# A change to a kernel

A Trainium2 kernel in raw Bass. Each change is traced through the code before it is run; then its result is given, and at the end why.

## The inputs

From the reference program:

~~~python
D_MODEL = 1024
BATCH = 1
SEQ = 512
DEPTH = 2
N_MIXERS = 2
EPS = 1e-6
NEG = -1e30
BIG = 1e9
ROPE_THETA = 500000.0
NSA_HEADS = 16
NSA_KV_GROUPS = 2
NSA_HEADS_PER_GROUP = NSA_HEADS // NSA_KV_GROUPS
HEAD_DIM = D_MODEL // NSA_HEADS
ROT_DIM = HEAD_DIM // 4
CMP_BLOCK = 32
CMP_STRIDE = 16
CMP_HIDDEN = 256
SEL_BLOCK = 64
SEL_TOPN = 8
WINDOW = 512
NSA_Q_BLOCK = 64
NSA_BRANCHES = 3
NSA_Q_COLS = NSA_HEADS * HEAD_DIM
NSA_KV_COLS = NSA_KV_GROUPS * HEAD_DIM
NSA_GATE_COLS = NSA_BRANCHES * NSA_HEADS
NSA_IN_COLS = NSA_Q_COLS + 2 * NSA_BRANCHES * NSA_KV_COLS + NSA_GATE_COLS
MLSTM_HEADS = 4
MLSTM_V_DIM = D_MODEL // MLSTM_HEADS
MLSTM_QK_DIM = MLSTM_V_DIM // 2
MLSTM_CHUNK = 64
GATE_SOFTCAP = 15.0
MLSTM_IN_COLS = 2 * MLSTM_HEADS * MLSTM_QK_DIM + 2 * MLSTM_HEADS * MLSTM_V_DIM + 2 * MLSTM_HEADS
N_EXPERTS = 32
N_GROUPS = 4
EXPERTS_PER_GROUP = N_EXPERTS // N_GROUPS
TOP_K = 2
D_EXPERT = 512
MOE_BLOCK = 128
~~~

The reference program's inputs, by name, type and shape:

~~~text
x: float32 [1, 512, 1024]
c: float32 [1, 1024]
ada_w: float32 [2, 1024, 6144]
ada_b: float32 [2, 6144]
norm_mix_gain: float32 [2, 1024]
norm_ffn_gain: float32 [2, 1024]
nsa_w_in: float32 [1, 1024, 1840]
nsa_w_out: float32 [1, 1024, 1024]
nsa_q_gain: float32 [1, 64]
nsa_k_gain: float32 [1, 3, 64]
nsa_cmp_pe: float32 [1, 2, 32, 64]
nsa_cmp_w1: float32 [1, 2, 2048, 256]
nsa_cmp_b1: float32 [1, 2, 256]
nsa_cmp_w2: float32 [1, 2, 256, 64]
nsa_cmp_b2: float32 [1, 2, 64]
mlstm_w_in: float32 [1, 1024, 3080]
mlstm_b_igate: float32 [1, 4]
mlstm_b_fgate: float32 [1, 4]
mlstm_norm_gain: float32 [1, 4, 256]
mlstm_w_out: float32 [1, 1024, 1024]
router_w: float32 [1024, 32]
router_b: float32 [32]
moe_w_gate: float32 [2, 32, 1024, 512]
moe_w_up: float32 [2, 32, 1024, 512]
moe_w_down: float32 [2, 32, 512, 1024]
~~~

## The kernel

This version passes the check below. Parts that the changes do not touch are left out, as marked.

~~~python
from contextlib import ExitStack
import concourse.bass as bass
from concourse import mybir
F32 = mybir.dt.float32
I32 = mybir.dt.int32
ALU = mybir.AluOpType
ACT = mybir.ActivationFunctionType
AX = mybir.AxisListType.X
P = 128
SEQ, D = 512, 1024
NT, KD = SEQ // P, D // P
LAYERS = 2
# ... lines 13 to 29 left out
EXPERTS, EGROUPS, EPG, DE = 32, 4, 8, 512
# ... lines 31 to 35 left out
ADA_BLOCKS, ADA_W = 16, 384
assert ADA_BLOCKS * ADA_W == ADA_COLS
SH_M, SC_M, G_M, SH_F, SC_F, G_F = (D * i for i in range(6))
GRANT = 1
# ... lines 40 to 52 left out
SLOT = AREA // 2
UP, DOWN = KD * DE, 2 * KD * DE
# ... lines 55 to 87 left out
R_GATE = 2304
R_SLOTS = R_GATE + D
def build_trunk(nc, x, c, ada_w, ada_b, norm_mix_gain, norm_ffn_gain,
# ... lines 91 to 100 left out
    with ExitStack() as ctx:
# ... lines 102 to 105 left out
        xs = sb("xs", [P, NT, D])
# ... lines 107 to 110 left out
        ada_buf = sb("ada_buf", [P, KD, ADA_W])
# ... lines 112 to 124 left out
        ps = ctx.enter_context(nc.psum_tensor("ps", [P, 8, 512], F32))
        sems = {}
        def sem(name):
            if name not in sems:
                sems[name] = ctx.enter_context(nc.semaphore(name))
            return sems[name]
# ... lines 131 to 133 left out
        gain_tile = [hT[:, 0:D]] + 3 * [ada_buf[:, :, :].rearrange("p k n -> p (k n)")[:, 0:D]]
# ... lines 135 to 172 left out
        def moe_w(k):
            return small[:, 96 + 4 * k:100 + 4 * k]
# ... lines 175 to 188 left out
        zb = [hn[:, 2 * D + D * u:2 * D + D * u + D] for u in range(2)]
        z_in = [[v[:, D * (2 * u + k):D * (2 * u + k) + D] for k in range(2)] for v in (hn, area[:, DOWN:SLOT]) for u in range(2)]
        xbT = hT[:, 0:D].rearrange("p (k s) -> p k s", k=KD)
        hid, sig, hidT = hT[:, 1024:1536], hT[:, 1536:2048], hT[:, 2048:2560].rearrange("p (k s) -> p k s", k=4)
        ffn_gate = arena[:, R_GATE:R_GATE + D]
# ... lines 194 to 202 left out
        def _(sp):
            def ada_load(layer, buf, b_expr, which, used):
                cols = bass.ds(b_expr * ADA_W, ADA_W)
                sp.wait_ge(sem(f"ada_read_{which}"), used + GRANT)
# ... lines 207 to 209 left out
            def ada_pairs(first, n):
                with sp.Fori(first // 2, (first + n) // 2) as i:
                    ada_load(0, ada_buf[:, :, :], i * 2, "a", i)
                    ada_load(0, arena[:, 0:KD * ADA_W].rearrange("p (k n) -> p k n", k=KD), i * 2 + 1, "b", i)
            def expert_load(l, e_expr, u, before):
# ... lines 215 to 217 left out
                if before is not None:
                    sp.wait_ge(sem(f"gu_{l}"), before * 2 - 1)
                sp.dma_start(parts[0], gate_rows[:, row, :, :]).then_inc(sem(f"wg_{l}_{u}"), 16)
                if before is not None:
                    sp.wait_ge(sem(f"gu_{l}"), before * 2)
                sp.dma_start(parts[1], up_rows[:, row, :, :]).then_inc(sem(f"wu_{l}_{u}"), 16)
                if before is not None:
                    sp.wait_ge(sem(f"y_{l}"), before)
                sp.dma_start(parts[2], down_rows[:, row, :, :]).then_inc(sem(f"wd_{l}_{u}"), 16)
            def moe_loads(l):
# ... lines 228 to 238 left out
                if l == 0:
                    sp.wait_ge(sem("ffn_gate"), 1)
                with sp.Fori(1, EXPERTS // 2) as i:
                    if l == 0:
                        ada_load(1, ada_buf[:, :, :], i - 1, "next", i - 1)
                    for u in range(2):
                        expert_load(l, i * 2 + u, u, i * 2 + (u - 1))
                if l == 0:
                    ada_load(1, ada_buf[:, :, :], ADA_BLOCKS - 1, "next", ADA_BLOCKS - 1)
                    sp.wait_ge(sem("y_0"), EXPERTS - 1)
                    sp.dma_start(area[:, M_QK:M_V].rearrange("p (k n) -> p k n", k=KD), mlstm_rows[:, :, 0:qk]).then_inc(sem("w_qk"), 16)
                    sp.wait_ge(sem("ada_read_next"), ADA_BLOCKS + GRANT)
                    sp.dma_start(gain_tile[2], norm_mix_gain[1:2, :].to_broadcast([P, D])).then_inc(sem("norm_gain"), 16)
                sp.wait_ge(sem("route_ready"), l + 1)
                n_ov = sp.value_load(route[0:1, 0:1], min_val=0, max_val=OVERFLOW)
                with sp.If(n_ov > 0), sp.Fori(0, n_ov) as j:
                    e = sp.value_load(route[0:1, bass.ds(j + 1, 1)], min_val=0, max_val=EXPERTS - 1)
                    expert_load(l, e, 1, j + EXPERTS)
                sp.wait_ge(sem(f"y_{l}"), n_ov + EXPERTS)
                sp.wait_ge(sem("z_whole"), l + 1)
                rows = z_dram[l].rearrange("(k t p) d -> p k t d", k=2, p=P)
                for t in range(NT):
                    for k in range(2):
                        sp.dma_start(z_in[t][k], rows[:, k, t, :]).then_inc(sem(f"z_in_{t}"), 16)
# ... lines 263 to 267 left out
            sp.dma_start(xs[:, :, :], x_d).then_inc(sem("x_ready_0"), 16)
# ... lines 269 to 283 left out
            sp.wait_ge(sem("ada_read_a"), ADA_BLOCKS // 2 + GRANT)
# ... lines 285 to 294 left out
            for t in range(NT):
                sp.wait_ge(sem(f"z_in_{t}"), 32)
# ... lines 297 to 308 left out
            for t in range(NT):
                sp.wait_ge(sem("x_ready_4"), t + 1)
                sp.dma_start(out_d[:, t, :], xs[:, t, :]).then_inc(sem("out_stored"), 16)
            sp.wait_ge(sem("out_stored"), 16 * NT)
        @block.gpsimd
        def _(pool):
# ... lines 315 to 320 left out
            def settled():
                pool.sem_inc(sem("pool_settled"), 1)
            def norm_shift(n):
                shift = SH_F if n % 2 else SH_M
                for t in range(NT):
                    pool.wait_ge(sem("hn_scaled"), NT * n + t + 1)
                    pool.tensor_tensor(hnt[:, t, :], hnt[:, t, :], mods[:, shift:shift + D], ALU.add)\
                        .then_inc(sem("hn_ready"), 1)
            def gather(l, b_expr, u, transposed):
                src = slot_tok[:, bass.ds(b_expr, 1)]
                pool.wait_ge(sem(f"xb_used_{l}"), transposed)
                pool.tensor_copy(slot_cur[:, u:u + 1], src).then_inc(sem(f"slot_cur_{l}_{u}"), 1)
            def gather_go(l, u, nth, s=None):
                pool.wait_ge(sem(f"slot_cur_{l}_{u}"), nth)
                settled()
                pool.indirect_dma_start(xb[u], None, hf_dram[l], bass.IndirectOffsetOnAxis(ap=slot_cur[:, u:u + 1], axis=0),
                                        bounds_check=last_row, oob_is_err=False).then_inc(sem(s or f"xb_{l}_{u}"), 16)
            def store(l, b_expr, u, stored=None):
                pool.wait_ge(sem(f"zb_{l}"), b_expr + 1 + GRANT)
# ... lines 340 to 342 left out
                pool.indirect_dma_start(z_dram[l], bass.IndirectOffsetOnAxis(ap=row_cur[:, u:u + 1], axis=0), zb[u], None,
                                        bounds_check=last_z, oob_is_err=False).then_inc(sem(stored or f"z_stored_{l}_{u}"), 16)
            def moe_pool(l):
# ... lines 346 to 350 left out
                with pool.Fori(2, EXPERTS // 2) as i:
# ... lines 352 to 357 left out
                pool.wait_ge(sem("route_ready"), l + 1)
                n_ov = pool.value_load(route[0:1, 0:1], min_val=0, max_val=OVERFLOW)
                with pool.If(n_ov > 0), pool.Fori(0, n_ov) as j:
                    gather(l, j + EXPERTS, 0, j + EXPERTS)
                    gather_go(l, 0, j + EXPERTS // 2 + 1)
                    store(l, j + EXPERTS, 0, stored=f"z_stored_{l}_ov")
                    pool.wait_ge(sem(f"z_stored_{l}_ov"), j * 16 + 16)
                    settled()
                for u in range(2):
                    pool.wait_ge(sem(f"z_stored_{l}_{u}"), 16 * (EXPERTS // 2))
                pool.sem_inc(sem("z_whole"), 1)
# ... lines 369 to 381 left out
        def _(pe):
            def ada_sum(u, b):
                pe.wait_ge(sem("ada_acc"), b + 1)
                pe.wait_ge(sem("ada_mods"), b + GRANT)
# ... lines 386 to 421 left out
            def nsa_transposes(t):
                pe.wait_ge(sem("nrm_ready"), t + 1)
                pe.wait_ge(sem("ada_mods"), ADA_BLOCKS + GRANT)
# ... lines 425 to 536 left out
            def x_transposes(l, u, nth, b):
                pe.wait_ge(sem(f"xb_{l}_{u}"), nth * 16 + 16)
# ... lines 539 to 543 left out
            def gate_up(l, u, nth, b):
# ... lines 545 to 547 left out
                for m in range(2):
                    pe.wait_ge(sem(f"w{'gu'[m]}_{l}_{u}"), nth * 16 + 16)
# ... lines 550 to 558 left out
            def down(l, u, nth, b):
                pe.wait_ge(sem(f"wd_{l}_{u}"), nth * 16 + 16)
                pe.wait_ge(sem(f"hidT_{l}"), b + 1)
                pe.wait_ge(sem(f"zb_{l}"), b + GRANT)
# ... lines 563 to 566 left out
                ins.then_inc(sem(f"y_{l}"), 1)
            def moe(l):
# ... lines 569 to 573 left out
                def step(u, nth, b, prev_nth, next_nth):
                    gate_up(l, u, nth, b)
                    if next_nth is not None:
                        x_transposes(l, 1 - u, next_nth, b + 1)
                    down(l, 1 - u, prev_nth, b - 1)
                    hid_transposes(l, b)
                with pe.Fori(0, EXPERTS // 2 - 1) as i:
                    step(1, i, i * 2 + 1, i, i + 1)
                    if l == 0:
                        ada_sum(0, i + ADA_BLOCKS)
                    step(0, i + 1, i * 2 + 2, i, i + 1)
                last = EXPERTS - 1
                step(1, last // 2, last, last // 2, None)
                if l == 0:
                    ada_sum(0, 2 * ADA_BLOCKS - 1)
                down(l, 1, last // 2, last)
                pe.wait_ge(sem("route_ready"), l + 1)
                n_ov = pe.value_load(route[0:1, 0:1], min_val=0, max_val=OVERFLOW)
                with pe.If(n_ov > 0), pe.Fori(0, n_ov) as j:
# ... lines 593 to 686 left out
            pe.sem_inc(sem("ada_summed"), GRANT)
            pe.wait_ge(sem("filled"), ONES_SET)
            pe.wait_ge(sem("consts"), 16)
            with pe.Fori(0, 4) as i:
# ... lines 691 to 710 left out
                    cmp_transposes(t - 1)
            cmp_transposes(NT - 1)
            pe.wait_ge(sem("pcT_ready"), NT)
            pe.wait_ge(sem("cmp_act"), CMP_VALUES)
            pe.wait_ge(sem("ada_mods"), ADA_BLOCKS + GRANT)
            for n in range(len(units) + 3):
                if n < len(units):
                    scores(n)
                if 2 <= n < len(units) + 2:
                    prob_transposes(n - 2)
                if n >= 3:
                    weighted_values(n - 3)
            pe.wait_ge(sem("oT_ready"), NT * PAIRS)
            out_project(0)
            norm_transposes(1)
            moe(0)
            norm_transposes(2)
            mlstm_project()
            mlstm()
            out_project(1)
            norm_transposes(3)
            moe(1)
        @block.scalar
        def _(act):
            count = [0]
            def link(ins):
                count[0] += 1
                ins.then_inc(sem("act_chain"), 1)
                act.wait_ge(sem("act_chain"), count[0])
            def ada_take(b):
                act.wait_ge(sem("ada_summed"), b + 1 + GRANT)
                act.activation(mods[:, bass.ds(b * ADA_W, ADA_W)], ps[:, 7, 0:ADA_W], ACT.Copy).then_inc(sem("ada_mods"), 1)
# ... lines 743 to 751 stand in the diff
                                            accum_out=ssq[:, t:t + 1]))
                        act.activation(rstd[:, t:t + 1], ssq[:, t:t + 1], ACT.Sqrt, bias=eps, scale=1.0 / D)\
                           .then_inc(sem("norm_std"), 1)
                    if t >= TAKE_LAG:
                        norm_take(n, t - TAKE_LAG)
            def norm_take(n, t):
# ... lines 758 to 768 stand in the diff
                    act.wait_ge(sem("nsa_tr"), t - 1)
                act.wait_ge(sem("filled"), NSA_ZEROED)
                act.wait_ge(sem("proj0_ready"), 4 * t + g + 1)
                if g < 2:
                    ins = act.activation(nrm[u][:, 512 * g:512 * g + 512], ps[:, g, :], ACT.Copy)
                elif g == 2:
                    act.activation(kcv[u], ps[:, 2, 0:256], ACT.Copy)
                    act.activation(nrm[u][:, 1024:1152], ps[:, 2, 256:384], ACT.Copy)
                    ins = act.activation(vals[:, t, 0, :], ps[:, 2, 384:512], ACT.Copy)
                else:
                    act.activation(nrm[u][:, 1152:1280], ps[:, 3, 0:128], ACT.Copy)
                    act.activation(vals[:, t, 1, :], ps[:, 3, 128:256], ACT.Copy)
                    ins = act.activation(gates[:, t * 48:(t + 1) * 48], ps[:, 3, 256:304], ACT.Sigmoid)
                ins.then_inc(sem("proj0_taken"), 1)
            def nsa_std(t):
                act.wait_ge(sem("head_var"), t + 1)
                act.activation(head_rstd(t % 2), head_rstd(t % 2), ACT.Sqrt).then_inc(sem("head_std"), 1)
            def nsa_take_T(t):
                cols = slice(t * P, (t + 1) * P)
                act.wait_ge(sem("nsa_tr"), t + 1)
                act.activation(qT[:, 0:4, cols], ps[:, 4, :].rearrange("p (r s) -> p r s", r=4), ACT.Copy)
                src = ps[:, 7, 0:256].rearrange("p (a s) -> p a s", a=2)
                for g in range(2):
                    rows = slice(64 * g, 64 * g + 64)
                    act.activation(kcvT[0:64, :, g, t * P + 1:t * P + 1 + P], src[rows, :, :], ACT.Copy)
                    ins = act.activation(kcvT[64:128, :, g, t * P:t * P + P], src[rows, :, :], ACT.Copy)
                ins.then_inc(sem("qT_a"), 1)
            def compress():
                for a in range(2):
                    act.wait_ge(sem("cmp_pe"), a + 1)
                    act.activation(hid_c[:, a, :], ps[0:64, a, 0:CMP_HIDDEN], ACT.Gelu_apprx_tanh).then_inc(sem("cmp_act"), 1)
                act.wait_ge(sem("cmp_pe"), HIDDEN_T)
                act.activation(hidT_c, ps[:, 2, 0:256].rearrange("p (q c) -> p q c", q=4), ACT.Copy).then_inc(sem("cmp_act"), 1)
                act.wait_ge(sem("cmp_pe"), CMP_OUT)
                for g in range(2):
                    for j in range(4):
                        ins = act.activation(vcbd[32 * j:32 * j + 32, g, 64 * j:64 * j + 64], ps[32 * g:32 * g + 32, 4, 0:DH],
                                             ACT.Copy)
# ... lines 807 to 812 left out
            def cmp_take(t):
                act.wait_ge(sem("pc_tr"), t + 1)
                act.activation(pcT[:, t, :, :], ps[:, 4 + t % 2, :].rearrange("p (q n) -> p q n", q=4), ACT.Copy)\
                   .then_inc(sem("pcT_ready"), 1)
            units = [(t, h) for t in range(NT) for h in range(HEADS)]
            def attend():
                for n in range(len(units) + 3):
                    if 2 <= n < len(units) + 2:
                        m = n - 2
                        t, h = units[m]
                        act.wait_ge(sem("prob_tr"), m + 1)
                        if m >= 2:
                            act.wait_ge(sem("pv"), m - 1)
                        act.activation(probT[:, m % 2, :, 0:(t + 1) * P], ps[:, 4:6, 0:(t + 1) * P], ACT.Copy)\
                           .then_inc(sem("probT"), 1)
                    if n < len(units):
                        t, h = units[n]
                        act.wait_ge(sem("neg_max"), n + 1)
                        if n >= 3:
                            act.wait_ge(sem("prob_tr"), n - 2)
                        for b in range(2):
                            ins = act.activation(prob[n % 3][:, b, 0:(t + 1) * P], ps[:, 2 * (n % 2) + b, 0:(t + 1) * P],
                                                 ACT.Exp, bias=neg_max(n % 2)[:, b:b + 1], scale=SCALE,
                                                 accum_out=sum_l(n % 2)[:, b:b + 1])
                        ins.then_inc(sem("exp_done"), 1)
                    if n >= 3 and (n - 3) % 2:
                        m = n - 3
                        t, h = units[m]
                        act.wait_ge(sem("pv"), m + 1)
                        act.activation(hTk[:, h // 2, t * P:(t + 1) * P], ps[:, 6 + (m // 2) % 2, 0:P], ACT.Copy)\
                           .then_inc(sem("oT_ready"), 1)
            def moe(l):
                act.wait_ge(sem("logits"), l + 1)
                act.activation(arena[:, R_AFF:R_AFF + P], ps[:, 6, 0:P], ACT.Sigmoid).then_inc(sem("affinity"), 1)
                act.activation(ffn_gate, mods[:, G_F:G_F + D], ACT.Copy).then_inc(sem("ffn_gate"), 1)
                def take_x(b):
                    act.wait_ge(sem(f"xb_used_{l}"), b + 1)
                    act.activation(xbT[:, 0:4, :], ps[:, 2, :].rearrange("p (k s) -> p k s", k=4), ACT.Copy)\
                       .then_inc(sem(f"xbT_a_{l}"), 1)
                def sigmoid(b):
# ... lines 853 to 901 stand in the diff
                if job < 8:
                    ins = act.activation(qT[:, job, :], src, ACT.Copy)
                elif job < 16:
                    t, half = divmod(job - 8, 2)
                    ins = act.activation(ml_vals[:, t, 2 * half:2 * half + 2, 0:DV], src.rearrange("p (h d) -> p h d", h=2), ACT.Copy)
                else:
                    t, half = divmod(job - 16, 2)
                    ins = act.activation(hnt[:, t, half * 512:(half + 1) * 512], src, ACT.Sigmoid)
                ins.then_inc(sem("proj1_taken"), 1)
            def mlstm_gates():
                act.wait_ge(sem("ml_gate_dve"), 1)
                link(act.activation(ml_li, ml_li, ACT.Tanh, scale=1.0 / SOFTCAP))
                link(act.activation(ml_li[:, :, MH:2 * MH], ml_li[:, :, MH:2 * MH], ACT.Exp, scale=-SOFTCAP))
                act.activation(ml_li[:, :, MH:2 * MH], ml_li[:, :, MH:2 * MH], ACT.Ln, bias=1.0).then_inc(sem("ml_gate_act"), 1)
            def mlstm():
                act.wait_ge(sem("ml_gate_dve"), 3)
                act.activation(ml_row(EXP_M)[0:MH, :], ml_row(EXP_M)[0:MH, :], ACT.Exp, scale=-1.0).then_inc(sem("ml_gate_act"), 1)
                act.wait_ge(sem("ml_gate_pe"), 3)
                act.activation(ml_cols, ps[:, 7, 0:128].rearrange("p (a n) -> p a n", a=2)[:, :, 0:16], ACT.Copy)\
                   .then_inc(sem("ml_gate_act"), 1)
                act.wait_ge(sem("ml_gate_act"), 3)
                for h in range(MH):
                    act.wait_ge(sem("ml_u"), h + 1)
                    act.wait_ge(sem("ml_diag"), h + 1)
                    for j in range(NT):
                        n = NT * h + j
                        if n >= 2:
                            act.wait_ge(sem("ml_at"), n - 1)
                        u_col = ml_cols[:, 0, j * MH + h:j * MH + h + 1]
                        ins = act.activation(ml_w(n % 2)[:, 0:P], ml_diag[:, j * P:(j + 1) * P], ACT.Exp, bias=u_col, scale=-1.0)
                        if j < NT - 1:
                            ins = act.activation(ml_w(n % 2)[:, P:(NT - j) * P], ps[:, 6 + h % 2, (j + 1) * P:SEQ], ACT.Exp,
                                                 bias=u_col, scale=-1.0)
                        ins.then_inc(sem("ml_w"), 1)
                    for t in range(NT):
                        at = t * MH + h
                        act.wait_ge(sem("ml_num"), NT * h + t + 1)
                        act.activation(ml_den[:, at:at + 1], ps[:, t, DV:VROW], ACT.Copy)
# ... lines 940 to 944 left out
                for t in range(NT):
                    act.wait_ge(sem("mo_tr"), 2 * t + 1)
                    act.activation(hTk[:, 0:4, t * P:(t + 1) * P], ps[:, 4 + 2 * (t % 2), :].rearrange("p (k s) -> p k s", k=4),
                                   ACT.Copy).then_inc(sem("mo_a"), 1)
            act.sem_inc(sem("ada_mods"), GRANT)
            act.wait_ge(sem("c_loaded"), 16)
            act.activation(cond[:, KD:2 * KD], cond[:, 0:KD], ACT.Sigmoid).then_inc(sem("cond_sig"), 1)
            with act.Fori(0, 8) as b:
                ada_take(b)
            norm(0)
            for i in range(8):
                nsa_take(i // 4, i % 4)
                ada_take(8 + i)
            nsa_std(0)
            nsa_std(1)
            for t in range(2, NT):
                nsa_take_T(t - 2)
                for g in range(4):
                    nsa_take(t, g)
                nsa_std(t)
            for t in range(2, NT):
                nsa_take_T(t)
            compress()
            for t in range(NT):
                cmp_exp(t)
                if t:
                    cmp_take(t - 1)
            cmp_take(NT - 1)
            attend()
            norm(1)
            moe(0)
            norm(2)
            for job in range(8):
                mlstm_take(job)
            mlstm_gates()
            for job in range(8, 24):
                mlstm_take(job)
# ... lines 982 to 989 stand in the diff
            def link(ins):
                count[0] += 1
                ins.then_inc(sem("dve_chain"), 1)
                dve.wait_ge(sem("dve_chain"), count[0])
            def ada_products(buf, u, done, steps):
                dve.wait_ge(sem("ada_summed"), done + GRANT)
                src = ada_bias[:, u, :]
                for k in range(KD):
                    ins = dve.scalar_tensor_tensor(out=ada_acc[:, u, :], in0=buf[:, k, :], scalar=cond[:, KD + k:KD + k + 1],
                                                   in1=src, op0=ALU.mult, op1=ALU.add)
                    src = ada_acc[:, u, :]
                    if k < KD - 1:
                        ins.then_inc(sem("ada_chain"), 1)
                        dve.wait_ge(sem("ada_chain"), steps * (KD - 1) + (k + 1))
                return ins
            def ada_block(which, buf, u, nth, b, summed):
                dve.wait_ge(sem(f"ada_loaded_{which}"), nth * 32 + 32)
                ada_products(buf, u, summed, b).then_inc(sem("ada_acc"), 1)
                dve.wait_ge(sem("ada_acc"), b + 1)
                dve.sem_inc(sem(f"ada_read_{which}"), 1)
            def norm(n, produce=None):
                scale = SC_F if n % 2 else SC_M
                dve.wait_ge(sem("norm_gain"), 16 * (n + 1))
                if n != 3:
                    dve.wait_ge(sem("ada_mods"), (8, ADA_BLOCKS, 2 * ADA_BLOCKS)[n] + GRANT)
                link(dve.scalar_tensor_tensor(out=mods[:, scale:scale + D], in0=mods[:, scale:scale + D], scalar=1.0,
                                              in1=gain_tile[n], op0=ALU.add, op1=ALU.mult))
                for t in range(NT + TAKE_LAG):
                    if produce and t < NT:
                        produce(t)
                    if 1 <= t <= NT:
                        v = t - 1
                        dve.wait_ge(sem("norm_std"), NT * n + v + 1)
                        link(dve.reciprocal(rstd[:, v:v + 1], rstd[:, v:v + 1]))
                        dve.scalar_tensor_tensor(out=hnt[:, v, :], in0=xs[:, v, :], scalar=rstd[:, v:v + 1],
                                                 in1=mods[:, scale:scale + D], op0=ALU.mult, op1=ALU.mult)\
# ... lines 1026 to 1032 left out
            def rope(heads, cos, sin, tmp):
# ... lines 1034 to 1044 left out
                return dve.tensor_tensor(x2, a, d, ALU.add)
            def nsa_norm(t):
# ... lines 1047 to 1051 left out
                for lo in range(0, 20, 8):
# ... lines 1053 to 1055 left out
                    link(dve.tensor_reduce(head_rstd(u)[:, lo:lo + n], sq.rearrange("p (h e) -> p h e", e=DH), AX, ALU.add))
                dve.tensor_scalar(head_rstd(u), head_rstd(u), 1.0 / DH, EPS, ALU.mult, ALU.add).then_inc(sem("head_var"), 1)
# ... lines 1058 to 1077 left out
            def compress():
                dve.wait_ge(sem("qT_a"), NT)
                for a in range(2):
                    for g in range(2):
                        for hi in range(2):
                            lo = 1 + 16 * hi
                            src = kcvT[:, a, g, lo:lo + SEQ].rearrange("p (c m two) -> p m c two", m=8, two=2)[:, :, :, 0]
                            ins = dve.tensor_tensor(blk[:, a, 8 * hi:8 * hi + 8, g * NC:(g + 1) * NC], src,
                                                    pe_t[:, a, 8 * hi:8 * hi + 8].rearrange("p (m o) -> p m o", o=1)
                                                    .to_broadcast([P, 8, NC]), ALU.add)
# ... lines 1088 to 1092 left out
                link(dve.tensor_reduce(head_ss[0:64, 0:1], ksq, AX, ALU.add))
                dve.tensor_scalar(head_ss[0:64, 1:2], head_ss[0:64, 0:1], 1.0 / DH, EPS, ALU.mult, ALU.add).then_inc(sem("cmp_dve"), 1)
# ... lines 1095 to 1105 left out
            def cmp_softmax(t):
# ... lines 1107 to 1114 left out
                dve.scalar_tensor_tensor(out=heads, in0=ps[:, 1 + t % 2, :].rearrange("p (h c) -> p h c", c=NC), scalar=SCALE,
                                         in1=mask, op0=ALU.mult, op1=ALU.add).then_inc(sem("cmp_s_read"), 1)
# ... lines 1117 to 1120 left out
                link(dve.tensor_reduce(r, heads, AX, ALU.add))
# ... lines 1122 to 1124 left out
                dve.tensor_tensor(heads, heads, over_slots(r), ALU.mult).then_inc(sem("pc_ready"), 1)
            units = [(t, h) for t in range(NT) for h in range(HEADS)]
            def attend():
                causal = cs[:, C_CAUSAL:C_CAUSAL + P].rearrange("p (o s) -> p o s", o=1).to_broadcast([P, 2, P])
                for n in range(len(units) + 3):
                    if n < len(units):
                        t, h = units[n]
                        u = n % 2
                        s = ps[:, 2 * u:2 * u + 2, :]
                        dve.wait_ge(sem("scores"), n + 1)
                        link(dve.tensor_tensor(s[:, :, t * P:(t + 1) * P], s[:, :, t * P:(t + 1) * P], causal, ALU.add))
                        link(dve.tensor_reduce(raw_max(u), s[:, :, 0:(t + 1) * P], AX, ALU.max))
                        dve.tensor_scalar(neg_max(u), raw_max(u), -SCALE, None, ALU.mult).then_inc(sem("neg_max"), 1)
                    if 1 <= n <= len(units):
                        m = n - 1
                        t, h = units[m]
                        u = m % 2
                        gate = gates[:, t * 48 + 16:t * 48 + 48].rearrange("p (b h) -> p b h", b=2)[:, :, h]
                        dve.wait_ge(sem("exp_done"), m + 1)
                        link(dve.reciprocal(inv_l(u), sum_l(u)))
                        link(dve.tensor_tensor(inv_l(u), inv_l(u), gate, ALU.mult))
                        for b in range(2):
                            p_b = prob[m % 3][:, b, 0:(t + 1) * P]
                            ins = dve.tensor_scalar(p_b, p_b, inv_l(u)[:, b:b + 1], None, ALU.mult)
                        ins.then_inc(sem("prob_ready"), 1)
            def residual(l, t):
                for half in range(2):
                    y = ps[:, 2 * (t % 2) + half, :]
                    cols = slice(half * 512, (half + 1) * 512)
                    dve.wait_ge(sem("y_ready"), 2 * (NT * l + t) + half + 1)
                    link(dve.tensor_tensor(y, y, mods[:, G_M + half * 512:G_M + (half + 1) * 512], ALU.mult))
                    dve.tensor_tensor(xs[:, t, cols], xs[:, t, cols], y, ALU.add).then_inc(sem("y_taken"), 1)
                    dve.wait_ge(sem("y_taken"), 2 * (NT * l + t) + half + 1)
# ... lines 1158 to 1170 stand in the diff
                def t_e(v):
                    return v.rearrange("p (t e) -> p t e", t=NT)
                def tg_e(v):
                    return v.rearrange("p (q e) -> p q e", e=EPG)
                AFF, CH, EQ, MSK, E1, E2, SUM, BLK, SLT, F, TMP = (a(r) for r in (R_AFF, R_CH, R_EQ, R_MSK, R_E1, R_E2, R_SUM,
                                                                                 R_BLK, R_SLOT, R_F, R_TMP))
                M1, M2, FI, GS, GO = (a(R_S + 16 * i, 16) for i in range(5))
                OV, CUM, EXC = (a(R_S + 96 + 32 * i, 32) for i in range(3))
                QUAD = [a(R_S + 192 + 4 * i, 4) for i in range(4)]
                AT_BLOCK, AT_SLOT = (a(R_S + 208 + 8 * i, 8) for i in range(2))
                OVX = a(R_S + 256, 8)
                CNT = a(R_S + 264, 32)
                OVC = a(R_S + 296, 8 * EXPERTS)
                def bc(v, shape):
                    return v.rearrange("p (q o) -> p q o", o=1).to_broadcast(shape)
                def row(lo, n, times):
                    return cs[:, lo:lo + n].rearrange("p (o e) -> p o e", o=1).to_broadcast([P, times, n])
                def first_of(values, best, hot, groups, per, iota):
                    v, h3 = (w.rearrange("p (q e) -> p q e", e=per) for w in (values, hot))
                    fi = FI[:, 0:groups]
                    link(dve.tensor_tensor(h3, v, bc(best, [P, groups, per]), ALU.is_equal))
                    link(dve.tensor_tensor(h3, h3, row(iota, per, groups), ALU.mult))
                    link(dve.tensor_reduce(fi, h3, AX, ALU.min))
                    link(dve.tensor_tensor(h3, row(iota, per, groups), bc(fi, [P, groups, per]), ALU.is_equal))
                dve.wait_ge(sem("affinity"), l + 1)
                dve.wait_ge(sem("router_w"), 48 * (l + 1))
                link(dve.tensor_tensor(t_e(CH), t_e(AFF), a(R_B, EXPERTS).rearrange("p (o e) -> p o e", o=1)
                                       .to_broadcast([P, NT, EXPERTS]), ALU.add))
                link(dve.tensor_reduce(M1, tg_e(CH), AX, ALU.max))
                first_of(CH, M1, E1, NT * EGROUPS, EPG, C_IOTA_8)
                link(dve.scalar_tensor_tensor(out=MSK, in0=E1, scalar=NEG, in1=CH, op0=ALU.mult, op1=ALU.add))
                link(dve.tensor_reduce(M2, tg_e(MSK), AX, ALU.max))
                first_of(MSK, M2, E2, NT * EGROUPS, EPG, C_IOTA_8)
                link(dve.tensor_tensor(GS, M1, M2, ALU.add))
# ... lines 1205 to 1209 left out
                dve.tensor_tensor(SUM, E1, E2, ALU.add).then_inc(sem("chosen"), 1)
                for k, e in enumerate((E1, E2)):
                    link(dve.tensor_tensor(TMP, AFF, e, ALU.mult))
                    link(dve.tensor_reduce(QUAD[1 + k], t_e(TMP), AX, ALU.add))
                link(dve.tensor_tensor(QUAD[3], QUAD[1], QUAD[2], ALU.add))
                link(dve.reciprocal(QUAD[3], QUAD[3]))
                dve.tensor_tensor(moe_w(0), QUAD[1], QUAD[3], ALU.mult)
                link(dve.tensor_tensor(moe_w(1), QUAD[2], QUAD[3], ALU.mult))
# ... lines 1218 to 1220 left out
                for dst, src in ((F, TMP), (OV, CNT)):
                    bound = SLOTS if dst is F else SLOTS + 1
                    link(dve.tensor_scalar(dst, src, float(bound), None, ALU.is_ge))
                    for m in range(1, SEQ // SLOTS - 1):
                        link(dve.scalar_tensor_tensor(out=dst, in0=src, scalar=float(bound + m * SLOTS), in1=dst,
                                                      op0=ALU.is_ge, op1=ALU.add))
                link(dve.scalar_tensor_tensor(out=SLT, in0=F, scalar=-float(SLOTS), in1=TMP, op0=ALU.mult, op1=ALU.add))
                link(dve.tensor_tensor_scan(CUM, OV, cs[:, C_ZERO:C_ZERO + EXPERTS], 0.0, ALU.add, ALU.add))
# ... lines 1229 to 1231 left out
                link(dve.scalar_tensor_tensor(out=t_e(TMP), in0=t_e(F), scalar=float(EXPERTS - 1),
                                              in1=EXC.rearrange("p (o e) -> p o e", o=1).to_broadcast([P, NT, EXPERTS]),
                                              op0=ALU.add, op1=ALU.add))
                link(dve.scalar_tensor_tensor(out=BLK, in0=F, scalar=0.0, in1=TMP, op0=ALU.is_gt, op1=ALU.mult))
                link(dve.tensor_tensor(t_e(BLK), t_e(BLK), row(C_IOTA_E, EXPERTS, NT), ALU.add))
                for k, e in enumerate((E1, E2)):
                    for dst, src in ((AT_BLOCK, BLK), (AT_SLOT, SLT)):
                        link(dve.tensor_tensor(TMP, src, e, ALU.mult))
                        link(dve.tensor_reduce(dst[:, k * NT:(k + 1) * NT], t_e(TMP), AX, ALU.add))
                hot, at_block, vals2 = (v.rearrange("p (i s) -> p i s", i=n_hot) for v in (slot_hot, block_hot, block_val))
                index = a(R_SLOTS, SLOTS).rearrange("p (o s) -> p o s", o=1)
                dve.tensor_tensor(hot, index.to_broadcast([P, n_hot, SLOTS]), bc(AT_SLOT, [P, n_hot, SLOTS]), ALU.is_equal)
                link(dve.tensor_tensor(at_block, index[:, :, 0:NB].to_broadcast([P, n_hot, NB]), bc(AT_BLOCK, [P, n_hot, NB]),
                                       ALU.is_equal))
                token = bc(cs[:, C_TOKEN:C_TOKEN + NT], [P, NT, NB])
                first, second = slice(0, NT), slice(NT, 2 * NT)
                dve.tensor_tensor(vals2[:, second, 0:NB], at_block[:, second, :], token, ALU.mult)
                dve.tensor_tensor(vals2[:, second, NB:2 * NB], at_block[:, second, :], token, ALU.mult)
                link(dve.tensor_tensor(vals2[:, first, 0:NB], at_block[:, first, :], token, ALU.mult))
                dve.scalar_tensor_tensor(out=vals2[:, first, NB:2 * NB], in0=at_block[:, first, :], scalar=-float(SEQ),
                                         in1=vals2[:, first, 0:NB], op0=ALU.mult, op1=ALU.add).then_inc(sem("hots_ready"), 1)
                dve.wait_ge(sem("slots_summed"), l + 1)
                dve.tensor_scalar(EQ[:, 0:NB], ps[:, 6, 384:384 + NB], float(NOBODY), None, ALU.add)
                link(dve.tensor_scalar(EQ[:, NB:2 * NB], ps[:, 6, 384 + NB:384 + 2 * NB], float(2 * SEQ), None, ALU.add))
                dve.tensor_copy(slot_row[:, :], EQ[:, NB:2 * NB])
                dve.tensor_copy(slot_tok[:, :], EQ[:, 0:NB]).then_inc(sem("slots_ready"), 1)
                ovc = OVC.rearrange("p (j e) -> p j e", e=EXPERTS)
                link(dve.tensor_tensor(ovc, CUM.rearrange("p (o e) -> p o e", o=1).to_broadcast([P, 8, EXPERTS]),
                                       bc(cs[:, C_IOTA_OV:C_IOTA_OV + 8], [P, 8, EXPERTS]), ALU.is_le))
                link(dve.tensor_reduce(OVX, ovc, AX, ALU.add))
                link(dve.tensor_scalar(OVX, OVX, float(EXPERTS - 1), None, ALU.min))
                dve.tensor_copy(route[:, 1:8], OVX[:, 0:7])
                dve.tensor_copy(route[:, 0:1], CUM[:, EXPERTS - 1:EXPERTS]).then_inc(sem("route_ready"), 1)
            def moe(l):
                def take_x(b):
                    dve.wait_ge(sem(f"xb_used_{l}"), b + 1)
                    dve.wait_ge(sem(f"gu_{l}"), b * 2)
                    dve.tensor_copy(xbT[:, 4:8, :], ps[:, 3, :].rearrange("p (k s) -> p k s", k=4)).then_inc(sem(f"xbT_d_{l}"), 1)
                def hidden(b):
                    dve.wait_ge(sem(f"sig_{l}"), b + 1)
                    dve.wait_ge(sem(f"hid_tr_{l}"), b)
                    dve.tensor_tensor(hid, sig, ps[:, 0, :], ALU.mult).then_inc(sem(f"silu_{l}"), 1)
# ... lines 1274 to 1296 stand in the diff
                                  gates[:, 96:104].rearrange("p (o g) -> p o g", o=1).to_broadcast([P, NT, 8]), ALU.add)\
                   .then_inc(sem("ml_gate_dve"), 1)
                dve.wait_ge(sem("ml_gate_act"), 1)
                dve.tensor_scalar(ml_li[:, :, 0:MH], ml_li[:, :, 0:MH], SOFTCAP, None, ALU.mult)
                dve.tensor_scalar(ml_li[:, :, MH:2 * MH], ml_li[:, :, MH:2 * MH], -1.0, None, ALU.mult).then_inc(sem("ml_gate_dve"), 1)
            def mlstm_rows():
                dve.wait_ge(sem("proj1_ready"), 16)
                dve.wait_ge(sem("ml_gate_pe"), 2)
                def r(i):
                    return ml_row(i)[0:MH, :]
                link(dve.memset(r(ZERO), 0.0))
                link(dve.tensor_copy(r(LF), ps[0:MH, 5, :]))
                link(dve.tensor_tensor_scan(r(CUM_B), r(LF), r(ZERO), 0.0, ALU.add, ALU.add))
                link(dve.tensor_tensor(r(U_IN), ps[0:MH, 6, :], r(CUM_B), ALU.subtract))
                link(dve.tensor_tensor_scan(r(U_MAX), r(U_IN), r(U_IN), 0.0, ALU.max, ALU.max))
                dve.tensor_copy(ml_sel, ident[0:MH, 0:MH].rearrange("p (h o) -> p h o", o=1).to_broadcast([MH, MH, P]))
                dve.tensor_tensor(r(EXP_M), r(CUM_B), r(U_MAX), ALU.add).then_inc(sem("ml_gate_dve"), 1)
            def mlstm():
                later = cs[:, C_CAUSAL_T:C_CAUSAL_T + P].rearrange("p (o s) -> p o s", o=1).to_broadcast([P, NT, P])
                def diagonal(h):
                    dve.wait_ge(sem("ml_u"), h + 1)
                    if h:
                        dve.wait_ge(sem("ml_w"), NT * h)
                    dve.tensor_tensor(ml_diag.rearrange("p (t s) -> p t s", t=NT),
                                      ps[:, 6 + h % 2, :].rearrange("p (t s) -> p t s", t=NT), later, ALU.add)\
                       .then_inc(sem("ml_diag"), 1)
                def weights(h, j):
                    n = NT * h + j
                    dve.wait_ge(sem("ml_s"), n + 1)
                    dve.wait_ge(sem("ml_w"), n + 1)
                    if n >= 2:
                        dve.wait_ge(sem("ml_num"), n - 1)
# ... lines 1329 to 1352 left out
                dve.tensor_scalar(ml_scale, ml_scale, 1.0 / DV, EPS, ALU.mult, ALU.add).then_inc(sem("ml_hvar"), 1)
# ... lines 1354 to 1365 left out
            def ada_pairs(first, n):
                with dve.Fori(first // 2, (first + n) // 2) as i:
                    ada_block("a", ada_buf, 0, i, i * 2, i * 2)
                    ada_block("b", arena_buf, 1, i, i * 2 + 1, i * 2)
            for which in ("a", "b", "next"):
                dve.sem_inc(sem(f"ada_read_{which}"), GRANT)
# ... lines 1372 to 1445 left out
~~~

## The check

Each version is built for the chip and then run in the instruction-level simulator with its race detector on. The run must end, and the outputs must be finite and agree with the reference within bounds. A version can fail by a data race, a semaphore race, a deadlock, NaN or inf, wrong values, a read of memory that it has not written, or a refusal by the build. The simulator fills memory that was never written with NaN and refuses most reads of bytes that still belong to an earlier tile. The race detector takes semaphore waits and drains, with what follows from them, as order. Queue order serves between TensorE's matmuls and transposes, except in the row-tile case below; on another engine it does not order a compute instruction's write after an earlier compute instruction's read, whatever the distance. It also counts as data races, when nothing orders them, two engines on one PSUM bank and 32-partition quadrant, reads included; two matmuls from different row tiles of one tiling mode into one bank and quadrant; and two Pool instructions in which different Q7 cores both read or both write the same 16 partitions, the cores being counted from each operand's start partition. A wait on an engine's compute instruction covers its earlier compute instructions. Most reads of SBUF or PSUM bytes last written under another tensor's name are refused, padding included.

## Change 1, to the kernel above

~~~diff
--- before.py
+++ after.py
@@ -743,9 +743,6 @@
             def norm(n):
                 act.wait_ge(sem("filled"), ONES_SET)
                 for t in range(NT + TAKE_LAG):
-                    if n == 2 and t <= NT:
-                        for v in ((0, 1) if t == 0 else (t + 1,)):
-                            scale_z(0, v)
                     if t < NT:
                         act.wait_ge(sem(f"x_ready_{n}"), 16 if n == 0 else t + 1)
                         link(act.activation(ps[:, 4:6, :], xs[:, t, :].rearrange("p (a n) -> p a n", a=2), ACT.Square,
@@ -758,11 +755,6 @@
                 act.wait_ge(sem("hT_tr"), 2 * (NT * n + t) + 1)
                 act.activation(hTk[:, 0:4, t * P:(t + 1) * P], ps[:, (t % 2) * 2, :].rearrange("p (k s) -> p k s", k=4),
                                ACT.Copy).then_inc(sem("hT_a"), 1)
-            def scale_z(l, t):
-                if t < NT:
-                    act.wait_ge(sem("route_ready"), l + 1)
-                    act.wait_ge(sem(f"z_in_{t}"), 32 * (l + 1))
-                    act.activation(z_in[t][0], z_in[t][0], ACT.Copy, scale=moe_w(0)[:, t:t + 1]).then_inc(sem("z_scaled"), 1)
             def nsa_take(t, g):
                 u = t % 2
                 if t >= 2:
@@ -853,49 +845,35 @@
                     act.wait_ge(sem(f"gu_{l}"), b * 2 + 1)
                     act.activation(sig, ps[:, 0, :], ACT.Sigmoid).then_inc(sem(f"sig_{l}"), 1)
                     act.wait_ge(sem(f"gu_{l}"), b * 2 + 2)
-                def take_y(b, u, nth):
-                    act.wait_ge(sem(f"y_{l}"), b + 1)
-                    if nth is not None:
-                        act.wait_ge(sem(f"z_stored_{l}_{u}"), nth * 16)
-                    act.activation(zb[u].rearrange("p (a n) -> p a n", a=2), ps[:, 4:6, :], ACT.Copy).then_inc(sem(f"zb_{l}"), 1)
                 def take_hid(b):
                     act.wait_ge(sem(f"hid_tr_{l}"), b + 1)
                     act.activation(hidT, ps[:, 6, :].rearrange("p (k s) -> p k s", k=4), ACT.Copy).then_inc(sem(f"hidT_{l}"), 1)
-                act.sem_inc(sem(f"zb_{l}"), GRANT)
                 take_x(0)
                 sigmoid(0)
                 take_x(1)
                 take_hid(0)
-                def step(u, b, prev_nth, last=False):
+                def step(b, last=False):
                     sigmoid(b)
                     if not last:
                         take_x(b + 1)
-                    take_y(b - 1, 1 - u, prev_nth)
                     take_hid(b)
-                def pair(i, prev_nth):
-                    step(1, i * 2 + 1, prev_nth)
+                with act.Fori(0, EXPERTS // 2 - 1) as i:
+                    step(i * 2 + 1)
                     if l == 0:
                         act.wait_ge(sem("ada_summed"), i + ADA_BLOCKS + 1 + GRANT)
                         act.activation(mods[:, bass.ds(i * ADA_W, ADA_W)], ps[:, 7, 0:ADA_W], ACT.Copy).then_inc(sem("ada_mods"), 1)
-                    step(0, i * 2 + 2, prev_nth)
-                pair(0, None)
-                with act.Fori(1, EXPERTS // 2 - 1) as i:
-                    pair(i, i)
-                last = EXPERTS - 1
-                step(1, last, last // 2, last=True)
+                    step(i * 2 + 2)
+                step(EXPERTS - 1, last=True)
                 if l == 0:
                     act.wait_ge(sem("ada_summed"), 2 * ADA_BLOCKS + GRANT)
                     act.activation(mods[:, (ADA_BLOCKS - 1) * ADA_W:ADA_COLS], ps[:, 7, 0:ADA_W], ACT.Copy)\
                        .then_inc(sem("ada_mods"), 1)
-                take_y(last, 1, last // 2)
-                act.wait_ge(sem(f"z_stored_{l}_0"), 16 * (EXPERTS // 2))
                 act.wait_ge(sem("route_ready"), l + 1)
                 n_ov = act.value_load(route[0:1, 0:1], min_val=0, max_val=OVERFLOW)
                 with act.If(n_ov > 0), act.Fori(0, n_ov) as j:
                     take_x(j + EXPERTS)
                     sigmoid(j + EXPERTS)
                     take_hid(j + EXPERTS)
-                    take_y(j + EXPERTS, 0, None)
             def mlstm_take(job):
                 act.wait_ge(sem("proj1_ready"), job + 1)
                 src = ps[:, job % 4, :]
@@ -982,8 +960,6 @@
             mlstm()
             norm(3)
             moe(1)
-            for t in range(NT):
-                scale_z(1, t)
         @block.vector
         def _(dve):
             count = [0]
@@ -1158,13 +1134,11 @@
                 dve.sem_inc(sem(f"x_ready_{2 * l + 1}"), 1)
                 dve.sem_inc(sem("w_out_used"), 1)
             def combine(l, t):
-                z0, z1 = z_in[t]
-                dve.wait_ge(sem("ffn_gate"), l + 1)
+                x, last = xs[:, t, :], f"x_ready_{2 * l + 2}"
                 dve.wait_ge(sem(f"z_in_{t}"), 32 * (l + 1))
-                dve.wait_ge(sem("z_scaled"), NT * l + t + 1)
-                link(dve.scalar_tensor_tensor(out=z0, in0=z1, scalar=moe_w(1)[:, t:t + 1], in1=z0, op0=ALU.mult, op1=ALU.add))
-                link(dve.tensor_tensor(z0, z0, ffn_gate, ALU.mult))
-                dve.tensor_tensor(xs[:, t, :], xs[:, t, :], z0, ALU.add).then_inc(sem(f"x_ready_{2 * l + 2}"), 1)
+                link(dve.scalar_tensor_tensor(out=x, in0=z_in[t][0], scalar=moe_w(0)[:, t:t + 1], in1=x, op0=ALU.mult, op1=ALU.add))
+                dve.scalar_tensor_tensor(out=x, in0=z_in[t][1], scalar=moe_w(1)[:, t:t + 1], in1=x, op0=ALU.mult, op1=ALU.add)\
+                   .then_inc(sem(last), 1)
             def routing(l):
                 def a(lo, n=P):
                     return arena[:, lo:lo + n]
@@ -1274,23 +1248,39 @@
                     dve.wait_ge(sem(f"silu_{l}"), b + 1)
                     dve.wait_ge(sem(f"gu_{l}"), b * 2 + 2)
                     dve.tensor_tensor(hid, hid, ps[:, 1, :], ALU.mult).then_inc(sem(f"hid_{l}"), 1)
+                def take_y(b, u, nth):
+                    dve.wait_ge(sem(f"y_{l}"), b + 1)
+                    if nth is not None:
+                        dve.wait_ge(sem(f"z_stored_{l}_{u}"), nth * 16)
+                    dve.tensor_tensor(zb[u].rearrange("p (a n) -> p a n", a=2), ps[:, 4:6, :],
+                                      ffn_gate.rearrange("p (a n) -> p a n", a=2), ALU.mult).then_inc(sem(f"zb_{l}"), 1)
+                def pair(i, nth):
+                    for u in range(2):
+                        hidden(i * 2 + 1 + u)
+                        take_x(i * 2 + 2 + u)
+                        take_y(i * 2 + u, u, nth)
+                        if l == 0 and u == 0:
+                            ada_block("next", ada_buf, 0, i, i + ADA_BLOCKS, i + ADA_BLOCKS)
+                dve.sem_inc(sem(f"zb_{l}"), GRANT)
+                dve.wait_ge(sem("ffn_gate"), l + 1)
                 take_x(0)
                 hidden(0)
                 take_x(1)
-                with dve.Fori(0, EXPERTS // 2 - 1) as i:
-                    for u in range(2):
-                        hidden(i * 2 + 1 + u)
-                        take_x(i * 2 + 2 + u)
-                        if l == 0 and u == 0:
-                            ada_block("next", ada_buf, 0, i, i + ADA_BLOCKS, i + ADA_BLOCKS)
+                pair(0, None)
+                with dve.Fori(1, EXPERTS // 2 - 1) as i:
+                    pair(i, i)
                 hidden(EXPERTS - 1)
+                take_y(EXPERTS - 2, 0, EXPERTS // 2 - 1)
+                take_y(EXPERTS - 1, 1, EXPERTS // 2 - 1)
                 if l == 0:
                     ada_block("next", ada_buf, 0, ADA_BLOCKS - 1, 2 * ADA_BLOCKS - 1, 2 * ADA_BLOCKS - 1)
                 dve.wait_ge(sem("route_ready"), l + 1)
                 n_ov = dve.value_load(route[0:1, 0:1], min_val=0, max_val=OVERFLOW)
                 with dve.If(n_ov > 0), dve.Fori(0, n_ov) as j:
+                    dve.wait_ge(sem(f"z_stored_{l}_0"), 16 * (EXPERTS // 2))
                     take_x(j + EXPERTS)
                     hidden(j + EXPERTS)
+                    take_y(j + EXPERTS, 0, None)
             def mlstm_gates():
                 dve.wait_ge(sem("ml_gate_pe"), 1)
                 dve.tensor_tensor(ml_li, ps[:, 4, 0:8 * NT].rearrange("p (t g) -> p t g", t=NT),
~~~

### Trace

Step 1. The diff, hunk by hunk.
- ACT `norm`: the interleaved `scale_z(0, v)` calls go.
- ACT `scale_z` goes, and with it its waits on `route_ready` and `z_in_{t}` and all increments of `z_scaled`.
- ACT `moe`: `take_y` goes (reads PSUM banks 4 and 5, writes `zb[u]`, increments `zb_{l}`), with its waits on `y_{l}` and `z_stored_{l}_{u}`, the `zb_{l}` grant and the wait for `z_stored_{l}_0` at 256. The pair loop becomes one `Fori(0, 15)`.
- The `scale_z(1, t)` tail goes.
- DVE `combine`: accumulates both z halves into `xs[:, t, :]` with two instructions; the waits on `ffn_gate` and `z_scaled` go.
- DVE `moe`: gains `take_y`, which multiplies banks 4 and 5 by `ffn_gate` into `zb[u]`, the `zb_{l}` grant, a wait on `ffn_gate`, a peeled `pair(0, None)`, and two tail `take_y` calls before the last `ada_block`.

Step 2. Removed `z_scaled`: does any wait remain on it? The only printed wait stood in `combine` and is deleted with it. The algebra also holds: the gate is applied per row before the store, so x + w0·z0 + w1·z1 is the old sum.

Step 3. `combine` order. The first `scalar_tensor_tensor` writes `x` under `link(...)`, which waits on `dve_chain` before the second reads `x`. The Trainium skill states that a same-engine read after write on VectorE needs a semaphore, and that link supplies it. `moe_w(0)` and `moe_w(1)` are written by DVE in `routing`; the second is linked, and that wait covers the first. Operands are three SBUF accesses and a [P, 1] scalar, which is legal.

Step 4. New `take_y` operands: `ps[:, 4:6, :]` viewed [P, 2, 512], `ffn_gate` in the same shape, output in SBUF. One tensor input is in PSUM and one in SBUF, so the one-PSUM-input limit is kept. ACT writes `ffn_gate` and increments `ffn_gate` once per layer; `dve.wait_ge(sem("ffn_gate"), l + 1)` stands before the first use.

Step 5. Banks 4 and 5 and the moved grant. ACT `norm` uses `ps[:, 4:6, :]` as scratch, and the old grant on ACT came after it. With the grant on DVE, can PE's `down(0)` write these banks too early? `down` also has `pe.wait_ge(sem(f"hidT_{l}"), b + 1)`, met by ACT's `take_hid(0)`, which is after the norm on ACT. Closed. In the other direction, `norm(2)` on ACT waits for `x_ready_2`, which DVE raises in `combine` after its last `take_y`.

Step 6. `zb` reuse in the loop. `pair(i, i)` calls `take_y(2i + u, u, i)`, which waits for `z_stored_{l}_{u}` at 16·i. At i = 1, u = 0 that is 16, the store of block 0; at i = 14 it is 224, the store of block 26 for u = 0. The tails wait at 15·16 = 240, the stores of blocks 28 and 29. The slots are safe. In the overflow loop, DVE waits for 256, and later trips follow the pool's wait on `z_stored_{l}_ov` before the next `gather`.

Step 7. First trip for waiting cycles, l = 0. DVE: `take_x(0)`, `hidden(0)`, `take_x(1)`, then `hidden(1)`, `take_x(2)`, `take_y(0)`, `ada_block(next, b=16)`. PE in `step(1, 0, 1, 0, 1)`: `gate_up(1)`, transposes for block 2, `down(0)`, `hid_transposes(1)`, then `ada_sum(0, 16)`. `down(0)` needs `zb_0` at 1, the grant, and raises `y_0` to 1; `take_y(0)` passes; then `ada_block` raises `ada_acc` to 17 and `ada_sum(0, 16)` passes. Next is `step(0, 1, 2, 0, 1)`, whose `down(1)` needs `zb_0` at 2: the grant plus `take_y(0)`. DVE's `take_y(1)` follows.

Step 8. Middle trip, i = 7. DVE runs `take_y(14)`, then `ada_block` with b = 23. PE runs `down(14)` inside `step(1, 7, 15, 7, 8)`, then `ada_sum(0, 23)`, then `down(15)` within the next step. DVE's `take_y(15)` comes after `ada_block(b=23)`. The two orders agree.

Step 9. The end, l = 0. PE's printed order is
`step(1, last // 2, last, last // 2, None)`
`ada_sum(0, 2 * ADA_BLOCKS - 1)`
`down(l, 1, last // 2, last)`.
The step contains `down(30)`, which needs `zb_0` at 31: the grant plus `take_y(0..29)`, met. It raises `y_0` to 31. Then `ada_sum(0, 31)` begins with `pe.wait_ge(sem("ada_acc"), b + 1)`, a wait for 32.

DVE's new order is `hidden(31)`, `take_y(30, 0, 15)`, `take_y(31, 1, 15)`, then `ada_block("next", ada_buf, 0, 15, 31, 31)`. `take_y(30)` passes with `y_0` = 31. `take_y(31)` waits for `y_0` at 32.

Can `y_0` reach 32 elsewhere? `down` increments it once per block by `ins.then_inc(sem(f"y_{l}"), 1)`; blocks 0 to 30 give 31, and the thirty-second is `down(31)`, behind `ada_sum(0, 31)` on PE.

Can `ada_acc` reach 32 elsewhere? `ada_block` raises it by one and then waits for exactly `b + 1`: the first sixteen blocks give 16, the loop's b = 16 to 30 give 31. The last comes only from the block behind `take_y(31)` on DVE. PE waits for DVE's `ada_block`, DVE waits for PE's `down(31)`: a cycle.

Step 10. Would the earlier placement have had this cycle? There `take_y(31)` stood on ACT after ACT's `ada_summed` wait, and DVE went from `hidden(31)` straight to `ada_block`, so `ada_acc` could reach 32 on its own. The move onto DVE makes the cycle. It involves no data and no overflow count, since it lies before `route_ready` on both engines. In layer 1 the `if l == 0` parts are absent, but the run does not arrive there.

Step 11. Remaining places. `ada_block` and `ada_sum` agree elsewhere as in steps 7 and 8. The ACT loop covers sigmoids 1 to 30 and then 31, with `take_x` up to 31, so its counts hold.

Step 12. Weighing. Semaphores, shapes, slots and values hold up to the tail of layer 0's expert loop. There PE stands at `ada_acc` ≥ 32 and DVE at `y_0` ≥ 32 on every schedule. No earlier race was found in the printed lines. The forecast is a deadlock in the first layer's MoE.

Verdict before the run: it deadlocks (chance of passing: 3 in 100).

### Result

The version deadlocked.

~~~text
DeadlockException: Deadlock detected!
simulate(): machine quiescent with 7 timeline(s) still parked — deadlock:
  Core 0: PE waits for DVE, DVE waits for PE.
  The program has branches, so an instruction said to be still to come may never run.
  Core 0: PE is stuck at I-2668 (EventSemaphore, just before kernel.py:386): ada_acc (Sem180) is 31 and must be >= 32. DVE I-6543 (TensorScalarPtr, kernel.py:974) would add 1, but comes 10 instructions after I-6525, where DVE is stuck.
  Core 0: DVE is stuck at I-6525 (EventSemaphore, just before kernel.py:1255): y_0 (Sem129) is 31 and must be >= 32. PE I-2680 (Matmult, kernel.py:565) would add 1, but comes 10 instructions after I-2668, where PE is stuck; 1 more instruction would add to it.
  Core 0: PL is stuck at I-549 (TensorCopy, kernel.py:340): zb_0 (Sem161) is 32 and must be >= 33. DVE I-6526 (TensorTensor, kernel.py:1255) would add 1, but comes 1 instruction after I-6525, where DVE is stuck; 1 more instruction would add to it.
  Core 0: ACT is stuck at I-4499 (Activation, kernel.py:869): ada_summed (Sem179) is 32 and must be >= 33. PE I-2669 (Matmult, kernel.py:386) would add 1, but comes 1 instruction after I-2668, where PE is stuck.
  Core 0: SP is stuck at I-211 (DMACopy, kernel.py:251): ada_read_next (Sem126) is 16 and must be >= 17. DVE I-6545 (EventSemaphore, just before kernel.py:1278) would add 1, but comes 11 instructions after I-6525, where DVE is stuck.
~~~

## Trying a fix

Step 9 found this cycle: PE's `ada_sum(0, 31)` holds at `ada_acc` 31 of 32, DVE's `take_y(31)` at `y_0` 31 of 32. DVE must follow PE's order, so `ada_block` belongs between the tail calls; pool, ACT and SP merely wait behind them.

~~~diff
--- before.py
+++ after.py
@@ -1272,7 +1272,7 @@
                 hidden(EXPERTS - 1)
                 take_y(EXPERTS - 2, 0, EXPERTS // 2 - 1)
-                take_y(EXPERTS - 1, 1, EXPERTS // 2 - 1)
                 if l == 0:
                     ada_block("next", ada_buf, 0, ADA_BLOCKS - 1, 2 * ADA_BLOCKS - 1, 2 * ADA_BLOCKS - 1)
+                take_y(EXPERTS - 1, 1, EXPERTS // 2 - 1)
                 dve.wait_ge(sem("route_ready"), l + 1)
                 n_ov = dve.value_load(route[0:1, 0:1], min_val=0, max_val=OVERFLOW)
~~~

After `take_y(30)`, `ada_block` needs `ada_summed` at 32, which the message shows, and the last load, whose expert load before it needs only `y_0` at 30. It raises `ada_acc` to 32, so PE passes to `down(31)`, `y_0` reaches 32 and `take_y(31)` runs. No count changes. The remaining risk is a fault past this point, in the overflow loop, `combine` or layer 1, where left-out lines matter; the printed waits there hold. Chance of passing: 90 in 100.

The patched version passed the check.

The run confirms that the swap removes the cycle and that nothing it hid fails in the simulator; the patched version was not run on a chip. The patch cures the fault and keeps `take_y` on DVE; layer 1 is unchanged. No order that could have worked is given up. The forecast's "needs only `y_0` at 30" is false: `expert_load` with `before` = 30 also waits for `gu_0` at 59 and 60. "DVE must follow PE's order" is stricter than the waits: `ada_block` before both tail calls would also close no cycle, since `down(30)` needs only `take_y(0)` to `take_y(29)` from DVE's `take_y` calls. Whether the overflow loop ran is not shown.

## Why change 1 failed

The rule comes from the code's own waits: the last `take_y` must stand behind everything that PE has to receive from DVE before it issues `down(l, 1, last // 2, last)`, and the last `ada_block` is such a thing.

A chip would be expected to hang too (not run): the Trainium skill's page on debugging hangs lists an unsatisfiable set of semaphore waits as a cause.

The trace in hindsight. The trace's forecast was right, and by the true cause. Step 9 decided it and holds: its recounts of the two counters are the message's two edges. Step 10 rightly names what the old placement on ACT protected. The patched version's pass bears out, for the simulator, the closings in steps 3 to 8 and 11, which the stopped run left open in part; whether that run entered the overflow loop of step 6 is not shown.

To carry over. When a consumer that waits on PE's last output moves to another engine, write out both engines' orders for the peeled tail after the loop, and check that nothing PE must receive before that output stands behind the consumer.
